# A change to a kernel

A Trainium2 kernel in Tile. Each change is traced through the code before it is run; then its result is given, and at the end why.

## The inputs

From the reference program:

~~~python
D_MODEL = 1024
BATCH = 1
SEQ = 512
DEPTH = 2
N_MIXERS = 2
N_ATTN_LAYERS = (DEPTH + 1) // 2
N_SSM_LAYERS = DEPTH // 2
HEAD_DIM = 64
ATTN_HEADS = D_MODEL // HEAD_DIM
ATTN_GROUPS = ((128, 1), (512, 4), (2048, 16))
N_ATTN_GROUPS = len(ATTN_GROUPS)
ATTN_WIDTH = ATTN_HEADS * HEAD_DIM
QKV_WIDTH = N_ATTN_GROUPS * 3 * ATTN_WIDTH
ALIBI_MAX_BIAS = 8.0
NEG_INF = -1e30
SSM_WIDTH = D_MODEL
SSM_GROUP_CH = 16
SSM_GROUPS = SSM_WIDTH // SSM_GROUP_CH
SSM_STATE = 64
SSM_DIRS = 2
SSM_DT_MIN = 1e-3
SSM_DT_MAX = 1e-1
FFN_HIDDEN = -(-8 * D_MODEL // (3 * 256)) * 256
NORM_EPS = 1e-6
kernel_name = "hybrid_dilated_attn_s5_encoder"
_drawn_inputs = setup_inputs
def setup_inputs(seed: int = 0) -> dict:
    key = jax.random.key(seed)
    ks = jax.random.split(key, 22)
    f32 = jnp.float32
    na, ns = N_ATTN_LAYERS, N_SSM_LAYERS
    g, p, c = SSM_GROUPS, SSM_STATE, SSM_GROUP_CH
    resid = (2 * DEPTH) ** -0.5
    def normal(k, shape, scale):
        return jax.random.normal(k, shape, f32) * scale
    def gain(k, shape):
        return 1.0 + 0.05 * jax.random.normal(k, shape, f32)
    return {
        "x": normal(ks[0], (BATCH, SEQ, D_MODEL), 1.0),
        "attn_norm": gain(ks[1], (na, D_MODEL)),
        "w_qkv": normal(ks[2], (na, D_MODEL, QKV_WIDTH), D_MODEL ** -0.5),
        "w_attn_out": normal(ks[3], (na, ATTN_WIDTH, D_MODEL), ATTN_WIDTH ** -0.5 * resid),
        "ssm_norm": gain(ks[4], (ns, D_MODEL)),
        "w_ssm_in": normal(ks[5], (ns, D_MODEL, SSM_WIDTH), D_MODEL ** -0.5),
        "a_re": -0.5 + 0.05 * jax.random.uniform(ks[6], (ns, SSM_DIRS, g, p), f32, -1.0, 1.0),
        "a_im": math.pi * jnp.arange(p, dtype=f32) + 0.05 * normal(ks[7], (ns, SSM_DIRS, g, p), 1.0),
        "log_dt": jax.random.uniform(ks[8], (ns, SSM_DIRS, g), f32,
                                     math.log(SSM_DT_MIN), math.log(SSM_DT_MAX)),
        "b_re": normal(ks[9], (ns, SSM_DIRS, g, p, c), (2 * c) ** -0.5),
        "b_im": normal(ks[10], (ns, SSM_DIRS, g, p, c), (2 * c) ** -0.5),
        "c_re": normal(ks[11], (ns, SSM_DIRS, g, c, p), p ** -0.5),
        "c_im": normal(ks[12], (ns, SSM_DIRS, g, c, p), p ** -0.5),
        "d_skip": normal(ks[13], (ns, SSM_WIDTH), 1.0),
        "w_glu": normal(ks[14], (ns, SSM_WIDTH, 2 * D_MODEL), SSM_WIDTH ** -0.5 * resid),
        "ffn_norm": gain(ks[15], (DEPTH, D_MODEL)),
        "w_ffn_in": normal(ks[16], (DEPTH, D_MODEL, 2 * FFN_HIDDEN), D_MODEL ** -0.5),
        "w_ffn_out": normal(ks[17], (DEPTH, FFN_HIDDEN, D_MODEL), FFN_HIDDEN ** -0.5 * resid),
        "final_norm": gain(ks[18], (D_MODEL,)),
    }
def setup_inputs(seed=0):
    import zlib
    import numpy as np
    out = dict(_drawn_inputs(seed))
    spreads = {}
    factors = {'attn_norm': 5.09,
     'ssm_norm': 32.164,
     'a_re': 200.0,
     'a_im': 2.877,
     'log_dt': 2.951,
     'b_re': 12.016,
     'b_im': 12.035,
     'c_re': 11.878,
     'c_im': 11.79,
     'ffn_norm': 4.906}
    for name, (base, spread) in spreads.items():
        noise = np.random.default_rng([zlib.crc32(name.encode()), seed]).standard_normal(out[name].shape)
        drawn = base * np.exp(spread * noise) if base else spread * noise
        out[name] = __import__('jax').numpy.asarray(drawn.astype(out[name].dtype))
    for name, factor in factors.items():
        out[name] = (out[name] * factor).astype(out[name].dtype)
    return out
~~~

## The kernel

This version passes the check below. Parts that the changes do not touch are left out, as marked.

~~~python
from contextlib import ExitStack
import numpy as np
import concourse.bass as bass
import concourse.tile as tile
from concourse import mybir
F32 = mybir.dt.float32
F32R = mybir.dt.float32r
ACTF = mybir.ActivationFunctionType
ALU = mybir.AluOpType
PSUM = bass.MemoryType.PSUM
P = 128
S = 512
D = 1024
KT = D // P
# ... lines 15 to 21 left out
def consts():
# ... lines 23 to 26 left out
    for v, b in enumerate((0, 1, 3)):
        tq = 128 * b + 4 * (q % 32) + q // 32
        for T in range(2):
# ... lines 30 to 47 left out
    part = np.arange(128)
    dmask = (part[:, None] % 32 == np.arange(16)[None, :]).astype(np.float32)
# ... lines 50 to 54 left out
    return ap.bitcast(F32)
class WStream:
    def __init__(self, k, units, swap, pool, la, sa):
        self.k, self.units, self.swap, self.pool, self.la, self.sa = k, units, swap, pool, la, sa
        self.nl = self.ns = self.n = 0
        self.raw, self.hl = {}, {}
        self.lo_engine = k.nc.vector
    def load_to(self, n):
        nc = self.k.nc
# ... lines 64 to 70 stand in the diff
            else:
                w = t[:, 0:ap.shape[1] * ap.shape[2]].rearrange("p (a b) -> p a b", a=ap.shape[1])
                nc.sync.dma_start(out=w, in_=ap)
            self.raw[self.nl] = w
            self.nl += 1
    def split_to(self, n):
        nc = self.k.nc
        while self.ns <= min(n, len(self.units) - 1):
            w = self.raw.pop(self.ns)
            a, b = w.shape[1], w.shape[2]
            hi = self.pool.tile([P, 1024], F32R, tag="whi", name="whi")
            lo = self.pool.tile([P, 1024], F32R, tag="wlo", name="wlo")
            hv, lv = (t[:, 0:a * b] for t in (hi, lo))
            wv = w.rearrange("p a b -> p (a b)")
            if self.ns in self.swap:
                src = w.rearrange("p a (g c) -> p a c g", c=16)
                h4, l4 = (t.rearrange("p (a c g) -> p a c g", a=a, c=16) for t in (hv, lv))
                nc.scalar.activation(out=h4, in_=src, func=ACTF.Copy)
                self.lo_engine.tensor_tensor(out=l4, in0=src, in1=fv(h4), op=ALU.subtract)
            else:
                nc.scalar.activation(out=hv, in_=wv, func=ACTF.Copy)
                self.lo_engine.tensor_tensor(out=lv, in0=wv, in1=fv(hv), op=ALU.subtract)
            self.hl[self.ns] = tuple(t.rearrange("p (a b) -> p a b", a=a) for t in (hv, lv))
            self.ns += 1
    def get(self, ahead=None):
        n = self.n
        self.n += 1
        self.load_to(n + self.la)
        self.split_to(n + (self.sa if ahead is None else ahead))
        return self.hl.pop(n)
class Bg:
# ... lines 102 to 106 left out
    def span(self, pieces, main_ns):
        self.flush()
        self.q = list(pieces)
        self.ratio = sum(c for c, _ in pieces) / main_ns * 1.02 if pieces else 0.0
        self.credit = 0.0
    def tick(self, ns):
# ... lines 113 to 115 left out
        while self.q and self.credit >= self.q[0][0] * 0.5:
            c, f = self.q.pop(0)
            self.credit -= c
            f()
    def flush(self):
        while self.q:
            self.q.pop(0)[1]()
# ... lines 123 to 125 left out
    def tile(self, shape, dt, tag, name):
        pool, tag = self.pools[self.n % len(self.pools)]
        self.n += 1
        return pool.tile(shape, dt, tag=tag, name=name)
class Later:
    def __init__(self, engine, ops):
        self.engine, self.ops = engine, ops
    def __getattr__(self, name):
        f = getattr(self.engine, name)
        return lambda *a, **kw: self.ops.append(lambda: f(*a, **kw))
class Tables:
    LOG2E = 1.4426950408889634
    MAGIC = 12582912.0
    def __init__(self, k, a, cst, ident, pool, dram, rho):
        self.nc, self.a, self.ident, self.pool = k.nc, a, ident, pool
        self.rho, self.spare = rho, []
        self.tags = [("Z", 1920), ("Tn", 1024), ("B", 1024), ("Tt", 1024), ("ph", 1024), ("tm", 512), ("tm2", 512)]
# ... lines 143 to 148 left out
    def scratch(self, n, cols):
        if not self.spare:
            tag, size = self.tags.pop()
            t = self.pool.tile([P, size], F32, tag=tag, name="sp_" + tag)
            self.spare = [t[:, i:i + 512] for i in range(0, size - 511, 512)]
        return self.spare.pop()[:, 0:cols]
    def t(self, n, shape, bufs=1, tag=None):
        return self.pool.tile([P] + list(shape), F32, tag=tag or n, name=n, bufs=bufs)
# ... lines 157 to 164 left out
    def exp(self, x, out, em1=None):
        V = self.V
        n = list(x.shape[1:])
# ... lines 168 to 170 left out
        V.tensor_scalar(out=xc, in0=x, scalar1=-87.0, scalar2=88.0, op0=ALU.max, op1=ALU.min)
        V.tensor_scalar(out=nf, in0=xc, scalar1=self.LOG2E, scalar2=self.MAGIC, op0=ALU.mult, op1=ALU.add)
        V.tensor_scalar(out=nf, in0=nf, scalar1=self.MAGIC, scalar2=None, op0=ALU.subtract)
        V.scalar_tensor_tensor(out=r, in0=nf, scalar=-0.693359375, in1=xc, op0=ALU.mult, op1=ALU.add)
        V.scalar_tensor_tensor(out=r, in0=nf, scalar=2.12194440e-4, in1=r, op0=ALU.mult, op1=ALU.add)
        f = [1.0, 1.0 / 2, 1.0 / 6, 1.0 / 24, 1.0 / 120, 1.0 / 720, 1.0 / 5040]
        V.tensor_scalar(out=p, in0=r, scalar1=f[6], scalar2=None, op0=ALU.mult)
# ... lines 178 to 180 left out
        V.tensor_scalar(out=ii, in0=nf, scalar1=127.0, scalar2=8388608.0, op0=ALU.add, op1=ALU.mult)
# ... lines 182 to 185 left out
        V.scalar_tensor_tensor(out=out, in0=p, scalar=1.0, in1=p2, op0=ALU.add, op1=ALU.mult)
    def sincos(self, x, s, c, cm1):
        V = self.V
# ... lines 189 to 193 left out
        V.tensor_scalar(out=k_, in0=x, scalar1=1.0 / two_pi, scalar2=self.MAGIC, op0=ALU.mult, op1=ALU.add)
        V.tensor_scalar(out=k_, in0=k_, scalar1=self.MAGIC, scalar2=None, op0=ALU.subtract)
        V.scalar_tensor_tensor(out=r, in0=k_, scalar=-P1, in1=x, op0=ALU.mult, op1=ALU.add)
        V.scalar_tensor_tensor(out=r, in0=k_, scalar=-P2, in1=r, op0=ALU.mult, op1=ALU.add)
        V.scalar_tensor_tensor(out=r, in0=k_, scalar=-P3, in1=r, op0=ALU.mult, op1=ALU.add)
        V.tensor_scalar(out=r, in0=r, scalar1=0.25, scalar2=None, op0=ALU.mult)
        V.tensor_tensor(out=y2, in0=r, in1=r, op=ALU.mult)
        fs = [-1.0 / 6, 1.0 / 120, -1.0 / 5040, 1.0 / 362880]
        fc = [-1.0 / 2, 1.0 / 24, -1.0 / 720, 1.0 / 40320, -1.0 / 3628800]
        V.tensor_scalar(out=p, in0=y2, scalar1=fs[3], scalar2=None, op0=ALU.mult)
        for f in fs[2::-1]:
            V.scalar_tensor_tensor(out=p, in0=p, scalar=f, in1=y2, op0=ALU.add, op1=ALU.mult)
        V.scalar_tensor_tensor(out=s, in0=p, scalar=1.0, in1=r, op0=ALU.add, op1=ALU.mult)
        V.tensor_scalar(out=p, in0=y2, scalar1=fc[4], scalar2=None, op0=ALU.mult)
        for f in fc[3::-1]:
            V.scalar_tensor_tensor(out=p, in0=p, scalar=f, in1=y2, op0=ALU.add, op1=ALU.mult)
        V.tensor_scalar(out=c, in0=p, scalar1=1.0, scalar2=None, op0=ALU.add)
# ... lines 211 to 215 left out
    def loads(self):
        nc, a = self.nc, self.a
        self.ld = self.pool.tile([64, 2, 2, 64], F32, name="ld")
        for i, n in enumerate(("a_re", "a_im")):
# ... lines 220 to 222 left out
        for d in range(2):
            nc.sync.dma_start(out=self.ldt[64 * d:64 * d + 64, :],
                                in_=bass.AP(tensor=lg.tensor, offset=lg.offset + 64 * d, ap=[[0, 64], [1, 64]]))
# ... lines 226 to 231 left out
    def params(self):
        nc = self.nc
        ops = []
        V = self.V = Later(nc.vector, ops)
        ps = self.psb.tile([P, 2, 64], F32, tag="b", name="aps2")
# ... lines 237 to 239 left out
        are, aim, dt = (ps_[:, 64 * i:64 * i + 64] for i in range(3))
# ... lines 241 to 244 left out
        V.tensor_tensor(out=zz[:, 0:64], in0=are, in1=dt, op=ALU.mult)
        V.tensor_scalar(out=zz[:, 64:128], in0=zz[:, 0:64], scalar1=8.0, scalar2=None, op0=ALU.mult)
        ez, em = self.t("ez", [128]), ps_[:, 320:448]
        self.exp(zz, ez, em)
        V.tensor_copy(self.rho, ez[:, 64:128])
        th = self.scratch("th", 448)
        V.tensor_tensor(out=th[:, 0:64], in0=aim, in1=dt, op=ALU.mult)
        for i in range(6):
            V.tensor_scalar(out=th[:, 64 * i + 64:64 * i + 128], in0=th[:, 0:64], scalar1=float(8 << i), scalar2=None, op0=ALU.mult)
        self.sn, self.cs = self.t("sn", [448]), self.t("cs", [448])
        cm = self.scratch("cm", 448)
        self.sincos(th, self.sn, self.cs, cm)
# ... lines 257 to 263 stand in the diff
        V.tensor_tensor(out=lm1, in0=lm1, in1=cm[:, 0:64], op=ALU.add)
        V.tensor_tensor(out=iv, in0=are, in1=are, op=ALU.mult)
        V.tensor_tensor(out=t2, in0=aim, in1=aim, op=ALU.mult)
        V.tensor_tensor(out=iv, in0=iv, in1=t2, op=ALU.add)
        V.reciprocal(out=iv, in_=iv)
        self.f = self.t("ff", [2, 64])
        li = pw[1][:, 0, :]
        for i, (x1, y1, x2, y2, op) in enumerate(((lm1, are, li, aim, ALU.add), (li, are, lm1, aim, ALU.subtract))):
            o = self.f[:, i, :]
            V.tensor_tensor(out=o, in0=x1, in1=y1, op=ALU.mult)
            V.tensor_tensor(out=t2, in0=x2, in1=y2, op=ALU.mult)
            V.tensor_tensor(out=o, in0=o, in1=t2, op=op)
# ... lines 276 to 279 left out
        b2 = [x.to_broadcast([P, 2, 64]) for x in q(2, 3)]
        self.cmul(V, *q(3, 5), *q(1, 3), *b2, tv[:, 0:2])
        b4 = [x.to_broadcast([P, 4, 64]) for x in q(4, 5)]
        self.cmul(V, *q(5, 9), *q(1, 5), *b4, tv)
        self.pin, self.pout = self.t("pin", [8, 2, 64]), self.t("pout", [8, 2, 64])
        for i in range(2):
# ... lines 286 to 290 left out
            def back(l, n):
                return bass.AP(tensor=v.tensor, offset=v.offset + 64 * l, ap=[list(v.ap[0]), [-64, n], [1, 64]])
# ... lines 293 to 295 left out
    def start(self):
        nc = self.nc
        self.Z = self.t("Z", [2, 4, 15, 16])
        nc.gpsimd.memset(self.Z, 0.0)
        self.bb = self.t("bb", [2, 144])
        nc.gpsimd.memset(self.bb[:, :, 128:144], 0.0)
    def load_T(self, T):
# ... lines 303 to 305 left out
        for i, (b, c) in enumerate((("b_re", "c_re"), ("b_im", "c_im"))):
# ... lines 307 to 310 left out
    def elem_C(self, T):
        nc = self.nc
        bt, ct = self.z[T]
        ps = self.psb.tile([P, 2, 128], F32, tag="b", name="cps")
# ... lines 315 to 317 left out
        nc.scalar.activation(out=self.C.rearrange("p i g c -> p i (g c)"), in_=ps, func=ACTF.Copy)
    def elem_ph(self, T, i):
# ... lines 320 to 325 left out
        base = [x[:, c0:c0 + 8].rearrange("p (g o) -> p g o", o=1).to_broadcast([P, 8, n]) for x in (self.cs, self.sn)]
        self.cmul(G, ph[:, 0, :, n:2 * n], ph[:, 1, :, n:2 * n], ph[:, 0, :, 0:n], ph[:, 1, :, 0:n], *base,
                  self.t("phT", [8, 32])[:, :, 0:n])
    def bc(self, w, i, g0):
        v = w[:, :, i, g0:g0 + 4].rearrange("p l (g o) -> p g l o", o=1)
        return v.to_broadcast([P, 4, 8, 16])
    def ch(self, x):
        return x.rearrange("p g (o c) -> p g o c", o=1).to_broadcast([P, 4, 8, 16])
    def elem_b(self, T):
        V = self.nc.vector
        bt = self.z[T][0]
        f = [self.f[:, i, 8 * T:8 * T + 8].rearrange("p (g o) -> p g o", o=1).to_broadcast([P, 8, 16]) for i in range(2)]
# ... lines 338 to 370 left out
        ps = self.psb.tile([P, 2, 2, 128], F32, tag="b", name="tps")
# ... lines 372 to 375 left out
    def band(self, T, s):
        nc = self.nc
        ps = self.psb.tile([P, 240], F32, tag="b", name="eps")
        for i in range(2):
            for k_ in range(4):
                g = 4 * s + k_
                nc.tensor.matmul(ps[32 * k_:32 * k_ + 32, :], self.bb[:, i, 16 * g:16 * g + 32],
                                 self.Z[:, i, k_].rearrange("p d c -> p (d c)"), start=(i == 0), stop=(i == 1))
        E = self.t("E", [240])
        nc.scalar.activation(out=E, in_=ps, func=ACTF.Copy)
# ... lines 386 to 395 left out
    def store_e(self, T, s):
        for k_ in range(4):
            e = self.E[32 * k_:32 * k_ + 16, :]
            self.nc.sync.dma_start(out=self.MD[T][:, :, 4 * s + k_, :].rearrange("l c x -> c l x"),
                                   in_=bass.AP(tensor=e.tensor, offset=e.offset, ap=[list(e.ap[0]), [16, 8], [1, 128]]))
    def pieces(self):
# ... lines 402 to 407 left out
        r.append((0, self.start))
        r.insert(0, (500, lambda: self.load_T(0)))
        for T in range(KT):
            for s in range(2):
                u = []
                if s == 0:
                    u += [(1000, lambda T=T: (self.elem_C(T), self.elem_b(T)))]
                    if T + 1 < KT:
                        u.append((500, lambda T=T: self.load_T(T + 1)))
# ... lines 417 to 422 left out
                u.append((500, lambda T=T, s=s: self.store_out(T, s)))
                u.append((2500, lambda T=T, s=s: self.band(T, s)))
                u.append((500, lambda T=T, s=s: self.store_in(T, s)))
                if s == 1:
                    u.append((500, lambda T=T: self.store_ph(T)))
                u.append((1000, lambda T=T, s=s: self.store_e(T, s)))
                r += u
        return r
def build(tc, a, out):
# ... lines 432 to 439 left out
    units = []
    def qk_units(p, lo=0, hi=7):
        order = [(0, 0), (0, 1), (1, 0), (1, 1), (2, 0), (2, 1), (0, 2)]
        for g, s in order[lo:hi]:
            units.append(col(wq, g * 3072 + s * 1024 + p * 128))
    def v_units(blk):
        for g in (1, 2):
            for half in range(2):
                units.append(col(wq, g * 3072 + 2048 + blk * 256, 256, half * 4, 4))
# ... lines 449 to 455 left out
    for m in range(KT):
        units.append(col(a["w_attn_out"][0], m * 128))
    def ffn_in_units(l, lo, hi):
        for j in range(lo, hi):
            units.append(col(a["w_ffn_in"][l], j * 128))
            units.append(col(a["w_ffn_in"][l], HID + j * 128))
    HALF = HT // 2
    for half in range(2):
        ffn_in_units(0, half * HALF, (half + 1) * HALF)
        for m in range(KT):
            units.append(col(a["w_ffn_out"][0], m * 128, 128, half * HALF, 8))
            units.append(col(a["w_ffn_out"][0], m * 128, 128, half * HALF + 8, HALF - 8))
    swap = range(len(units), len(units) + KT)
# ... lines 469 to 481 stand in the diff
            units.append(a["w_ffn_out"][1][kp * 256:(kp + 1) * 256, fh * 512:(fh + 1) * 512].rearrange("(k p) f -> p k f", p=P))
    with ExitStack() as ctx:
        left = ctx.enter_context(tc.tile_pool(name="const", bufs=1, side="left"))
        wpool = ctx.enter_context(tc.tile_pool(name="w", bufs=3, side="left"))
        right = ctx.enter_context(tc.tile_pool(name="hT", bufs=1, side="right"))
        ctx.enter_context(tc.manual_schedule())
        ws = WStream(k, units, swap, wpool, 3, 2)
        cst = left.tile([P, NCONST], F32, name="cst")
# ... lines 490 to 502 left out
        def norm_tile(pool, i, m, src_psum=None):
            src = hT[m] if src_psum is None else src_psum
            hi = pool.tile([P, S], F32R, tag=f"hi{m}", name=f"xhi{m}")
            lo = pool.tile([P, S], F32R, tag=f"lo{m}", name=f"xlo{m}")
            nc.scalar.activation(out=hi, in_=src, func=ACTF.Copy, scale=gains[:, gcol[i], m:m + 1])
            nc.vector.scalar_tensor_tensor(out=lo, in0=src, scalar=gains[:, gcol[i], m:m + 1], in1=fv(hi),
                                           op0=ALU.mult, op1=ALU.subtract)
            return hi, lo
        I32 = mybir.dt.int32
        GUESS = 1597463007.0 - 2.0 ** 22 - 2.0 ** 30
        def rs_col(ms, r):
            y = left.tile([P, 4], F32, name="ny", bufs=2)
            t = left.tile([P, 4], F32, name="nt", bufs=2)
            nc.vector.tensor_scalar(out=y, in0=ms, scalar1=-0.5 / D, scalar2=-0.5 * EPS, op0=ALU.mult, op1=ALU.add)
# ... lines 517 to 522 left out
        def rs_bcast(pspool, tag, r, rsB):
            ps = pspool.tile([P, S], F32, tag=tag, name="rsps")
            for q in range(4):
                nc.tensor.matmul(ps[:, q * 128:(q + 1) * 128], r[:, q:q + 1].to_broadcast([P, P]), ident,
                                 start=True, stop=True)
            nc.scalar.activation(out=rsB, in_=ps, func=ACTF.Copy)
        xs = ExitStack()
        Xp = xs.enter_context(tc.tile_pool(name="X", bufs=1, side="right"))
# ... lines 531 to 534 left out
        at, atp = ExitStack(), ExitStack()
        ap_ = at.enter_context(tc.tile_pool(name="attn", bufs=1, side="left"))
        pss = atp.enter_context(tc.tile_pool(name="pss", bufs=2, space=PSUM))
# ... lines 538 to 548 left out
        for c in range(4):
# ... lines 550 to 553 left out
            xin.append(t)
            if c == 1:
                ws.load_to(0)
        ws.load_to(2)
        for g, r0 in ((a["ssm_norm"], 0), (a["ffn_norm"], 8)):
            nc.sync.dma_start(out=grow[1][r0:r0 + 8 * g.shape[0], :], in_=g.rearrange("n (k p) -> (n k) p", p=P))
        nc.sync.dma_start(out=cst[:, 0:1024], in_=a["const"][:, 0:1024])
        nc.scalar.activation(out=cols[:, 60:61], in_=ones, func=ACTF.Exp)
# ... lines 562 to 571 left out
        def first_mm(kts, parts):
# ... lines 573 to 625 left out
        def gemm_a(X, dst, wl=None, ks=range(KT), start=True, stop=True, hook=None):
            hi, lo = wl if wl is not None else ws.get()
            ks = list(ks)
            for kt in ks:
                if hook and kt == hook[0]:
                    hook[1]()
                for j, (w, x) in enumerate(((hi, X[kt][0]), (hi, X[kt][1]), (lo, X[kt][0]))):
                    nc.tensor.matmul(dst, w[:, kt, :], x, start=(start and kt == ks[0] and j == 0),
                                     stop=(stop and kt == ks[-1] and j == 2))
                bg.tick(3 * MM)
# ... lines 636 to 711 left out
        def emit_v(blk):
            for g in (1, 2):
                V = ap_.tile([P, 4, 4, 2, 64], F32R, tag=f"VB{g}", name=f"VB{g}")
                ps = [psg.tile([P, 2, 256], F32, tag="g", name="vps") for _ in range(2)]
                wl = [ws.get(), ws.get(ahead=1)]
                for rp in range(2):
                    for half in range(2):
                        hi, lo = wl[half]
# ... lines 720 to 770 left out
        def sc2(p, rp):
            cc = [head(2 * p + e) for e in range(2)]
            q = qk[p]
            pp = [pss.tile([P, 2, 256], F32, tag="s", name="sps") for e in range(2)]
            for j in range(2):
                r = 2 * rp + j
                cs = slice(r * 128, (r + 1) * 128)
                for i, (nq, nk) in enumerate((("q2", "k2"), ("q3", "k3"))):
                    for e in range(2):
                        rows = slice(64 * e, 64 * e + 64)
# ... lines 781 to 878 left out
        def W(h):
# ... lines 880 to 904 left out
        def sq_add(m, acc):
            sq = Yp.tile([P, S], F32, tag="sq", name="sq", bufs=1)
# ... lines 907 to 911 left out
        def rs_begin(acc, pool, tag):
            ps = pool.tile([P, S], F32, tag=tag, name="msps")
            for r in range(4):
                nc.tensor.matmul(ps[:, r:r + 1], acc[:, r * 128:(r + 1) * 128], ones, start=True, stop=True)
            r_ = left.tile([P, 4], F32, tag="rcol", name="rcol", bufs=2)
            rs_col(ps[:, 0:4], r_)
            return r_
        def rs_end(r_, pool, tag):
            rB = left.tile([P, S], F32, tag="rsB", name="rsB2", bufs=1)
# ... lines 921 to 923 left out
        def xo(m, eng):
            hi = Xp.tile([P, S], F32R, tag=f"hi{m}", name=f"ohi{m}")
            lo = Xp.tile([P, S], F32R, tag=f"lo{m}", name=f"olo{m}")
# ... lines 927 to 935 left out
        first = []
        bg.span(tailp, 4 * (KT - 1) * 3 * MM - 3500)
        for m in range(4):
            wl = ws.get(ahead=min(1, 3 - m))
# ... lines 940 to 950 left out
            if m + 3 < 4:
# ... lines 952 to 954 left out
                wl = [wk[:, l:l + 1, :] for l in range(2)]
# ... lines 956 to 958 left out
        for wl, ps in first:
# ... lines 960 to 962 left out
        Yp = ctx.enter_context(tc.tile_pool(name="Y", bufs=1, side="left"))
        f0 = ExitStack()
        acc = Yp.tile([P, S], F32, tag="acc", name="acc", bufs=1)
# ... lines 966 to 968 left out
        tabs = Tables(k, a, cst, ident, tb, dram, left.tile([P, 64], F32, name="rho"))
        tabs.loads()
        total = (KT - 5) * 24 * MM - 48 * MM + 2 * (HALF * 2 * 24 + KT * HALF * 3) * MM * 0.925
        Y = []
        for m in range(KT):
# ... lines 974 to 988 left out
            Y.append(norm_tile(Yp, 1, m))
            sq_add(m, acc)
        os_.close()
        xs.close()
        def ffn_in(hp, ep, psp, X, st, lo_, hi_, off, hid, pool_mult):
            def evac(j, gp, up):
                rB = st["rB"]
                g = ep.tile([P, S], F32, tag="g", name="g", bufs=2)
                u = ep.tile([P, S], F32, tag="u", name="u", bufs=2)
                nc.vector.tensor_tensor(out=g, in0=gp, in1=rB, op=ALU.mult)
                nc.scalar.activation(out=g, in_=g, func=ACTF.Silu)
                nc.vector.tensor_tensor(out=u, in0=up, in1=rB, op=ALU.mult)
                eng = nc.gpsimd if pool_mult else nc.vector
                eng.tensor_tensor(out=u, in0=u, in1=g, op=ALU.mult)
                hi = hp.tile([P, S], F32R, tag=f"hh{j - off}", name="hh")
                lo = hp.tile([P, S], F32R, tag=f"hl{j - off}", name="hl")
                nc.scalar.activation(out=hi, in_=u, func=ACTF.Copy)
                nc.vector.tensor_tensor(out=lo, in0=u, in1=fv(hi), op=ALU.subtract)
                hid[j] = (hi, lo)
            late = []
            for j in range(lo_, hi_):
                gp = psp.tile([P, S], F32, tag="f", name="gps2")
                if st["rB"] is None and not late:
                    up = psp.tile([P, S], F32, tag="f", name="ups")
                    both = [(ws.get(ahead=1), gp), (ws.get(ahead=1), up)]
                    bg.hold = True
                    for wl, o in both:
                        gemm_a(X, o, wl=wl, ks=range(KT - 1), stop=False)
                    r_ = rs_begin(*st["acc"])
                    for wl, o in both:
                        gemm_a(X, o, wl=wl, ks=[KT - 1], start=False)
                    bg.hold = False
                    late.append((j, gp, up))
                    continue
                def finish():
                    st["rB"] = rs_end(r_, *st["acc"][1:])
                    evac(*late.pop())
                gemm_a(X, gp, hook=(2, finish) if late else None)
                up = psp.tile([P, S], F32, tag="f", name="ups")
                gemm_a(X, up)
                evac(j, gp, up)
        def silu_state(acc, pool, tag):
            return {"rB": None, "acc": (acc, pool, tag)}
        hp0 = f0.enter_context(tc.tile_pool(name="hid0", bufs=1, side="right"))
        e0 = f0.enter_context(tc.tile_pool(name="e0", bufs=1, side="right"))
        st = silu_state(acc, psb, "b")
        hid = {}
        Z = []
        acc2 = Yp.tile([P, S], F32, tag="acc", name="acc2", bufs=1)
        ld = {}
        tbx2 = []
        def load_tab(T, *names):
            for n in names:
                shape, src = {"Ti": ([8, 2, 128], tabs.TinD[T]), "ph": ([2, S], tabs.PhD[T]), "Bt": ([2, 8, 128], tabs.BD[T]),
                              "Mt": ([8, 128], tabs.MD[T].rearrange("l c g x -> (l c) g x"))}[n]
                t = tbx2[0].tile([P] + shape, F32, tag=n, name=n, bufs=2)
                nc.sync.dma_start(out=t, in_=src)
                ld.setdefault(T, {})[n] = t
        stx = ExitStack()
        for half in range(2):
            ffn_in(hp0, e0, psf, Y, st, half * HALF, (half + 1) * HALF, half * HALF, hid, False)
            for m in range(KT):
                ps = psf.tile([P, S], F32, tag="f", name="fps")
                hs_ = [hid[half * HALF + i] for i in range(HALF)]
                gemm_a(hs_[:8], ps, stop=False)
                gemm_a(hs_[8:], ps, ks=range(HALF - 8), start=False)
                if half == 0:
                    nc.vector.tensor_tensor(out=hT[m], in0=ps, in1=hT[m], op=ALU.add)
                else:
                    t = e0.tile([P, S], F32, tag="g", name="hn", bufs=2)
                    nc.vector.tensor_tensor(out=t, in0=ps, in1=hT[m], op=ALU.add)
                    nc.scalar.activation(out=hT[m].rearrange("p (h r j) -> p r h j", h=2, r=4),
                                         in_=t.rearrange("p (r j h) -> p r h j", h=2, r=4), func=ACTF.Copy)
                    Z.append(norm_tile(Yp, 2, m))
                    sq_add(m, acc2)
                if half == 1 and m == 3:
                    bg.span([], 1)
                    tbx.close()
                    tbx2.append(stx.enter_context(tc.tile_pool(name="stab", bufs=1, side="left")))
                if half == 1 and m >= 3 and m < 7:
                    load_tab((m - 3) // 2, *(("Mt", "Bt"), ("Ti", "ph"))[m % 2])
        f0.close()
        gs.close()
        s0 = ExitStack()
        sp = s0.enter_context(tc.tile_pool(name="ssm", bufs=1, side="right"))
        pV = s0.enter_context(tc.tile_pool(name="psV", bufs=1, space=PSUM))
        pY = s0.enter_context(tc.tile_pool(name="psY", bufs=2, space=PSUM))
        pT = s0.enter_context(tc.tile_pool(name="psT", bufs=1, space=PSUM))
        p1 = s0.enter_context(tc.tile_pool(name="ps1", bufs=2, space=PSUM))
        Us = [sp.tile([P, 576], F32, name=f"U{i}")[:, 0:528].rearrange("p (g j) -> p g j", g=8) for i in range(3)]
        for t in Us:
            nc.vector.memset(t[:, :, 0:1], 0.0)
# ... lines 1081 to 1088 stand in the diff
            Ti = ld[T]["Ti"]
            U = Us[T % 3]
# ... lines 1091 to 1104 stand in the diff
            rho = rr[T % 2].rearrange("p g j -> p (g j)")
            V = vt.pop(T)
            Vr, Vi = (V[:, i].rearrange("p g j -> p (g j)") for i in range(2))
            tl = lambda n, b=1: sp.tile([P, S], F32, tag=n, name=n, bufs=b)
            W = []
            for A_, B_, op in ((Vr, Vi, ALU.add), (Vi, Vr, ALU.subtract)):
                t1, t2 = tl("t1", 2), tl("t2", 2)
                nc.vector.tensor_tensor(out=t1, in0=A_, in1=C, op=ALU.mult)
                nc.vector.tensor_tensor(out=t2, in0=B_, in1=Sn, op=ALU.mult)
                nc.gpsimd.tensor_tensor(out=t1, in0=t1, in1=t2, op=op)
                W.append(t1)
# ... lines 1116 to 1136 stand in the diff
        yT = {}
        def s_out(T, q):
            Bt, Mt = ld[T]["Bt"], ld[T]["Mt"]
            U = Us[T % 3]
            if q == 0:
                yps[T] = pY.tile([P, 4, 8, 16], F32, tag="y", name="yps")
            y = yps[T]
            R = xs_[T]
            for i in range(3):
                for gp in range(2):
                    g = q + 4 * gp
                    o = y[64 * gp:64 * gp + 64, q].rearrange("p l c -> p (l c)")
                    if i == 0:
                        nc.tensor.matmul(o, U[:, g, 1:65], Mt[:, g, :], start=True, stop=False)
                    else:
                        nc.tensor.matmul(o, R[i - 1][:, g, :], Bt[:, i - 1, g, :], start=False, stop=(i == 2))
        def s_gelu(T):
            if T % 2 == 0:
                ysb[T // 2] = sp.tile([P, 8, 2, 4, 16], F32, tag="ys", name="ys", bufs=1)
            nc.scalar.activation(out=ysb[T // 2][:, :, T % 2], in_=yps.pop(T).rearrange("p q l c -> p l q c"),
                                 func=ACTF.Gelu_apprx_tanh)
        def s_tr(t2):
            yt = pT.tile([P, 8, 2, 64], F32, tag="yt", name="yt")
            for l in range(8):
                nc.tensor.transpose(yt[:, l].rearrange("p g j -> p (g j)"),
                                    ysb[t2][:, l].rearrange("p t q c -> p (t q c)"), ident)
            for gp in range(2):
                hi = sp.tile([P, 8, 64], F32R, name=f"yh{t2}{gp}")
                lo = sp.tile([P, 8, 64], F32R, name=f"yl{t2}{gp}")
                nc.scalar.activation(out=hi, in_=yt[:, :, gp, :], func=ACTF.Copy)
                nc.vector.tensor_tensor(out=lo, in0=yt[:, :, gp, :], in1=fv(hi), op=ALU.subtract)
                yT[2 * t2 + gp] = tuple(x.rearrange("p l j -> p (l j)") for x in (hi, lo))
        def V_pieces(T):
            s_rho(T)
            p = [(350, lambda g=g: s_v(T, g)) for g in range(8)]
            c, f = p[-1]
            return p[:-1] + [(c, lambda: (f(), s_scan(T)))]
        def O_pieces(T):
            p = [(846, lambda q=q: s_out(T, q)) for q in range(4)]
            c, f = p[-1]
            r = p[:-1] + [(c, lambda: (f(), s_gelu(T)))]
            return r
        def run(pieces):
            for c, f in pieces:
                f()
        us = {}
        def s_u(T, ps, rB):
            us[T] = sp.tile([P, S], F32, tag="u", name="u", bufs=2)
            nc.vector.tensor_tensor(out=us[T], in0=ps, in1=rB, op=ALU.mult)
        def s_move(T, lo_=0, hi_=8):
            for l in range(lo_, hi_):
                nc.sync.dma_start(out=Us[T % 3][112 - 16 * l:128 - 16 * l, :, 1:65], in_=us[T][:, 64 * l:64 * l + 64])
        ws.lo_engine = nc.gpsimd
        late = []
        for T in range(KT):
            if T == 2:
                ps = pT.tile([P, 8, 2, 64], F32, tag="yt", name="sps2")[:, 0:4].rearrange("p a b c -> p (a b c)")
            else:
# ... lines 1195 to 1214 stand in the diff
                s_move(T)
            run(V_pieces(T - 2))
            load_tab(T, "Ti")
            if T > 2:
                load_tab(T - 1, "ph")
                run(O_pieces(T - 3))
                s_move(T)
                load_tab(T - 1, "Mt", "Bt")
                if T % 2 == 0:
                    late.append((0, lambda T=T: s_tr((T - 3) // 2)))
        ws.lo_engine = nc.vector
        early = []
        def glu_early(pool, tag, ks=range(6), hook=None, **kw):
            wl = ws.get(**kw)
# ... lines 1229 to 1250 stand in the diff
        def glu_mm(pool, tag):
# ... lines 1252 to 1266 stand in the diff
            nc.vector.tensor_tensor(out=hT[m], in0=hT[m], in1=sg, op=ALU.add)
            X3.append(norm_tile(Yp, 3, m))
            sq_add(m, acc3)
        s0.close()
        stx.close()
        f1 = ExitStack()
        e1 = f1.enter_context(tc.tile_pool(name="e1", bufs=1, side="left"))
        hp1 = f1.enter_context(tc.tile_pool(name="hid1", bufs=1, side="left"))
# ... lines 1275 to 1278 left out
        hrow = [e1.tile([P, D], F32, name=f"hr{q}") for q in range(4)]
        def h_tr(q, half):
            ps = pB.tile([P, S], F32, tag=f"t{q}", name="hps")
            for i in range(4):
                m = half * 4 + i
                nc.tensor.transpose(ps[:, i * 128:(i + 1) * 128], hT[m][:, q * 128:(q + 1) * 128], ident)
            nc.scalar.activation(out=hrow[q][:, half * 512:half * 512 + 512], in_=ps, func=ACTF.Copy)
# ... lines 1286 to 1290 left out
        gfin = [Yp.tile([P, S], F32, tag=tg, name="gfin", bufs=1) for tg in ("acc", "sq")]
        for i in range(2):
            nc.scalar.dma_start(out=gfin[i], in_=bass.AP(tensor=fn.tensor, offset=fn.offset + i * S, ap=[[0, P], [1, S]]))
        ssum = cols[:, 32:40].rearrange("p (q h) -> p q h", q=4)
        ov = out.rearrange("(j l) d -> l j d", l=8)
        def fin_half(q, fh, ps):
            hv = hrow[q][:, fh * 512:fh * 512 + 512]
            nc.vector.tensor_tensor(out=hv, in0=ps, in1=hv, op=ALU.add)
            sq = e1.tile([P, S], F32, tag="g", name="fsq", bufs=2)
            nc.scalar.activation(out=sq, in_=hv, func=ACTF.Square, accum_out=ssum[:, q, fh:fh + 1])
            if fh == 0:
                nc.gpsimd.tensor_tensor(out=hv, in0=hv, in1=gfin[0], op=ALU.mult)
        def fin_tok(q):
            sc = cols[:, 40 + 8 * (q % 2):48 + 8 * (q % 2)]
            y, r_, t = (sc[:, i:i + 1] for i in range(3))
            nc.vector.scalar_tensor_tensor(out=y, in0=ssum[:, q, 1:2], scalar=-0.5 / D, in1=ssum[:, q, 0:1],
# ... lines 1307 to 1313 left out
            nc.scalar.activation(out=h0, in_=h0, func=ACTF.Copy, scale=r_)
# ... lines 1315 to 1318 left out
        for fh in range(2):
            pool_, tg = ((pA, ["f"] * 4), (pB, ["t0", "t1", "t2", "t3"]))[fh]
            ps = [pool_.tile([P, S], F32, tag=tg[q], name="ops2") for q in range(4)]
            def mms(q, w, kp):
                for kk in range(2):
                    kt = 2 * kp + kk
                    xh, xl = (x[:, q * 128:(q + 1) * 128] for x in hid[kt])
                    for j, (x, ww) in enumerate(((xh, w[0]), (xh, w[1]), (xl, w[0]))):
# ... lines 1327 to 1329 left out
            for kp in range(NK - last):
                w = ws.get()
                for q in range(4):
                    mms(q, w, kp)
            if last:
                wl = [ws.get() for _ in range(last)]
                for q in range(4):
                    for i in range(last):
                        mms(q, wl[i], NK - last + i)
                    fin_half(q, 1, ps[q])
                    fin_tok(q)
            else:
                for q in range(4):
                    fin_half(q, 0, ps[q])
                nc.vector.tensor_scalar(out=ssum[:, :, 0], in0=ssum[:, :, 0], scalar1=-0.5 / D, scalar2=-0.5 * EPS,
# ... lines 1345 to 1348 left out
def kernel(**inputs):
# ... lines 1350 to 1357 left out
    out = nc.dram_tensor("out", (S, D), F32, kind="ExternalOutput").ap()
# ... lines 1359 to 1362 left out
~~~

## The check

Each version is built for the chip and then run in the instruction-level simulator with its race detector on. The run must end, and the outputs must be finite and agree with the reference within bounds. A version can fail by a data race, a semaphore race, a deadlock, NaN or inf, wrong values, a read of memory that it has not written, or a refusal by the build. The simulator fills memory that was never written with NaN and refuses most reads of bytes that still belong to an earlier tile. Tile gives a tile its slot at its first write; tiles of one tag take their slots in the order in which the code first writes them, while other ready work may be reordered; a deadlock over slots is found when the kernel is built.

## Change 1, to the kernel above

~~~diff
--- before.py
+++ after.py
@@ -64,7 +64,12 @@
         while self.nl <= min(n, len(self.units) - 1):
             ap = self.units[self.nl]
             t = self.pool.tile([P, 1024], F32, tag="wraw", name="wraw")
-            if isinstance(ap, list):
+            if isinstance(ap, list) and len(ap[0]) == 4:
+                w = t.rearrange("p (a b) -> p a b", a=4)
+                for rows, g, part, src in ap:
+                    nc.sync.dma_start(out=w[rows].rearrange("p (c d) b -> p c d b", d=2)[:, :, g, part * 128:part * 128 + 128],
+                                      in_=src)
+            elif isinstance(ap, list):
                 w = t.rearrange("p (a b) -> p a b", a=KT)
                 for rows, g, src in ap:
                     nc.sync.dma_start(out=w[rows].rearrange("p (c d) b -> p c d b", d=2)[:, :, g, :], in_=src)
@@ -257,7 +262,6 @@
         pw = [self.scratch(n, 512).rearrange("p (l g) -> p l g", l=8) for n in ("pwr", "pwi")]
         V.tensor_tensor(out=pw[0][:, 0, :], in0=ez[:, 0:64], in1=self.cs[:, 0:64], op=ALU.mult)
         V.tensor_tensor(out=pw[1][:, 0, :], in0=ez[:, 0:64], in1=self.sn[:, 0:64], op=ALU.mult)
-        V.tensor_scalar(out=self.sn[64:128, :], in0=self.sn[64:128, :], scalar1=-1.0, scalar2=None, op0=ALU.mult)
         t1 = self.scratch("pt1", 512)
         t1, t2, iv, lm1 = t1[:, 0:256], t1[:, 256:320], t1[:, 320:384], t1[:, 384:448]
         V.tensor_tensor(out=lm1, in0=em[:, 0:64], in1=self.cs[:, 0:64], op=ALU.mult)
@@ -469,13 +473,25 @@
     for m in range(KT):
         units.append(col(a["w_ssm_in"][0], m * 128))
     glu = a["w_glu"][0]
-    for m in range(KT):
+    def glu_full(m):
         for part in range(2):
             f0 = part * D + m * 128
             units.append([(slice(64 * u, 64 * u + 64), g,
                            bass.AP(tensor=glu.tensor, offset=glu.offset + (128 * u + 64 * g) * 2 * D + f0,
                                    ap=[[2 * D, 64], [256 * 2 * D, 4], [1, 128]]))
                           for u in range(2) for g in range(2)])
+    def glu_half(m, half):
+        units.append([(slice(64 * u, 64 * u + 64), g, part,
+                       bass.AP(tensor=glu.tensor, offset=glu.offset + (512 * half + 128 * u + 64 * g) * 2 * D + part * D + m * 128,
+                               ap=[[2 * D, 64], [256 * 2 * D, 2], [1, 128]]))
+                      for u in range(2) for g in range(2) for part in range(2)])
+    LATE = range(4, KT)
+    for m in LATE:
+        glu_half(m, 0)
+    for m in range(4):
+        glu_full(m)
+    for m in LATE:
+        glu_half(m, 1)
     ffn_in_units(1, 0, HT)
     for fh in range(2):
         for kp in range(HT // 2):
@@ -1081,8 +1097,7 @@
             nc.vector.memset(t[:, :, 65:66], 0.0)
         rr = [sp.tile([P, 8, 64], F32, name=f"rr{i}") for i in range(2)]
         for t in rr:
-            nc.vector.memset(t[0:64, :, 0:1], 0.0)
-            nc.vector.memset(t[64:128, :, 63:64], 0.0)
+            nc.vector.memset(t[:, :, 0:1], 0.0)
         xs_ = {}
         vt = {}
         def s_v(T, g):
@@ -1091,14 +1106,14 @@
             if g == 0:
                 vt[T] = pV.tile([P, 2, 8, 64], F32, tag="V", name="V")
             V = vt[T]
+            us_ = (U[:, g, 0:64], bass.AP(tensor=U.tensor, offset=U.offset + 66 * g + 65, ap=[list(U.ap[0]), [-1, 64]]))
             for ri in range(2):
                 for d in range(2):
-                    nc.tensor.matmul(V[64 * d:64 * d + 64, ri, g, :], Ti[:, g, ri, 64 * d:64 * d + 64],
-                                     U[:, g, 2 * d:2 * d + 64], start=(g == 0), stop=(g == 7))
+                    nc.tensor.matmul(V[64 * d:64 * d + 64, ri, g, :], Ti[:, g, ri, 64 * d:64 * d + 64], us_[d],
+                                     start=(g == 0), stop=(g == 7))
         def s_rho(T):
             v = tabs.rho[:, 8 * T:8 * T + 8].rearrange("p (g o) -> p g o", o=1)
-            for rows, js in ((slice(0, 64), slice(1, 64)), (slice(64, 128), slice(0, 63))):
-                nc.scalar.activation(out=rr[T % 2][rows, :, js], in_=v[rows].to_broadcast([64, 8, 63]), func=ACTF.Copy)
+            nc.scalar.activation(out=rr[T % 2][:, :, 1:64], in_=v.to_broadcast([P, 8, 63]), func=ACTF.Copy)
         def s_scan(T):
             ph = ld[T]["ph"]
             C, Sn = ph[:, 0, :], ph[:, 1, :]
@@ -1116,21 +1131,25 @@
             Q = []
             for i in range(2):
                 q = W[i]
-                nc.vector.tensor_tensor_scan(out=q[0:64], data0=rho[0:64], data1=W[i][0:64], initial=0.0,
-                                             op0=ALU.mult, op1=ALU.add)
-                def rev(t):
-                    t = t[64:128]
-                    return bass.AP(tensor=t.tensor, offset=t.offset + S - 1, ap=[list(t.ap[0]), [-1, S]])
-                nc.vector.tensor_tensor_scan(out=rev(q), data0=rev(rho), data1=rev(W[i]), initial=0.0,
-                                             op0=ALU.mult, op1=ALU.add)
+                nc.vector.tensor_tensor_scan(out=q, data0=rho, data1=W[i], initial=0.0, op0=ALU.mult, op1=ALU.add)
                 Q.append(q)
-            R = []
+            xx[T] = []
             for i, (A_, B_, op) in enumerate(((Q[0], Q[1], ALU.subtract), (Q[1], Q[0], ALU.add))):
-                x, t2 = tl(f"x{i}"), tl("t2", 2)
+                x, t2 = Yp.tile([P, S], F32, tag=("sq", "acc")[i], name="xx", bufs=1), tl("t2", 2)
                 nc.vector.tensor_tensor(out=x, in0=A_, in1=C, op=ALU.mult)
                 nc.vector.tensor_tensor(out=t2, in0=B_, in1=Sn, op=ALU.mult)
                 nc.gpsimd.tensor_tensor(out=x, in0=x, in1=t2, op=op)
-                R.append(x.rearrange("p (g j) -> p g j", g=8))
+                xx[T].append(x)
+        xx = {}
+        def s_R(T):
+            R = []
+            for i, x in enumerate(xx.pop(T)):
+                r = sp.tile([P, 8, 64], F32, tag=f"x{i}", name=f"x{i}", bufs=1)
+                nc.scalar.activation(out=r[0:64], in_=x[0:64].rearrange("p (g j) -> p g j", g=8), func=ACTF.Copy)
+                b = x[64:128]
+                nc.scalar.activation(out=r[64:128], func=ACTF.Copy,
+                                     in_=bass.AP(tensor=b.tensor, offset=b.offset + 63, ap=[list(b.ap[0]), [64, 8], [-1, 64]]))
+                R.append(r)
             xs_[T] = R
         yps = {}
         ysb = {}
@@ -1195,20 +1214,25 @@
                 ps = p1.tile([P, S], F32, tag="f", name="sps2")
             if T == 0:
                 ps0, r0 = ps, []
-                gemm_a(Z, ps, hook=(7, lambda: r0.append(rs_begin(acc2, pY, "y"))))
+                gemm_a(Z, ps)
                 continue
             if T == 1:
+                ps1 = ps
+                gemm_a(Z, ps, hook=(2, lambda: r0.append(rs_begin(acc2, pY, "y"))))
+                continue
+            if T == 2:
                 def first():
                     r0.append(rs_end(r0.pop(), pY, "y"))
-                    s_u(0, ps0, r0[0])
-                    s_move(0)
-                gemm_a(Z, ps, hook=(3, first))
+                    for i, p_ in enumerate((ps0, ps1)):
+                        s_u(i, p_, r0[0])
+                        s_move(i)
+                gemm_a(Z, ps, hook=(1, first))
                 rB = r0[0]
-                s_u(1, ps, rB)
-                s_move(1)
-                continue
-            gemm_a(Z, ps)
+            else:
+                gemm_a(Z, ps)
             run(late)
+            if T > 2:
+                s_R(T - 3)
             late = []
             s_u(T, ps, rB)
             if T == 2:
@@ -1229,22 +1253,35 @@
             ps = pool.tile([P, S], F32, tag=tag, name="pe")
             gemm_a(yT, ps, wl=wl, ks=ks, stop=False, hook=hook)
             early.append((wl, ps))
-        glu_early(p1, "f", ks=range(4), ahead=1)
+        parts = {}
+        def glu_part(m):
+            hi, lo = ws.get()
+            for part in range(2):
+                ps = p1.tile([P, S], F32, tag="f", name="pe")
+                gemm_a(yT, ps, wl=tuple(w[:, :, part * 128:part * 128 + 128] for w in (hi, lo)), ks=range(4))
+                t = Yp.tile([P, S], F32, tag=("hi", "lo")[part] + str(m), name="gpart")
+                nc.scalar.activation(out=t, in_=ps, func=ACTF.Copy)
+                parts[m, part] = t
+        ws.lo_engine = nc.gpsimd
+        s_R(KT - 3)
         run(V_pieces(KT - 2))
-        ws.lo_engine = nc.gpsimd
-        ws.split_to(ws.n + 1)
-        ws.lo_engine = nc.vector
         load_tab(KT - 1, "ph")
+        glu_part(LATE[0])
         run(O_pieces(KT - 3))
         load_tab(KT - 1, "Mt", "Bt")
-        glu_early(p1, "f", ks=range(4), ahead=1, hook=(2, lambda: s_tr(2)))
+        glu_part(LATE[1])
+        s_R(KT - 2)
         run(V_pieces(KT - 1))
+        glu_part(LATE[2])
+        s_tr(2)
         run(O_pieces(KT - 2))
-        for wl, ps in early:
-            gemm_a(yT, ps, wl=wl, ks=(4, 5), start=False, stop=False)
-        glu_early(pY, "y", ks=range(2), ahead=0)
+        ws.lo_engine = nc.vector
+        glu_part(LATE[3])
+        s_R(KT - 1)
         run(O_pieces(KT - 1))
-        gemm_a(yT, early[2][1], wl=early[2][0], ks=range(2, 6), start=False, stop=False, hook=(4, lambda: s_tr(KT // 2 - 1)))
+        glu_early(p1, "f", ahead=1)
+        s_tr(KT // 2 - 1)
+        glu_early(p1, "f", ahead=1)
         Yl = [yT[q] for q in range(KT)]
         acc3 = Yp.tile([P, S], F32, tag="acc", name="acc3", bufs=1)
         X3 = []
@@ -1252,15 +1289,25 @@
             if early:
                 wl, ps = early.pop(0)
                 gemm_a(Yl, ps, wl=wl, ks=range(6, KT), start=False)
-                if len(early) == 2:
-                    ws.split_to(ws.n)
+                if early:
+                    ws.split_to(ws.n + 1)
             else:
                 ps = pool.tile([P, S], F32, tag=tag, name="pg")
                 gemm_a(Yl, ps)
             return ps
         for m in range(KT):
-            pa = glu_mm(pY, "y")
-            pg = glu_mm(p1, "f")
+            if m in LATE:
+                wl, pp = ws.get(), []
+                for part in range(2):
+                    ps = (pY, p1)[part].tile([P, S], F32, tag="yf"[part], name="pg")
+                    gemm_a(Yl[4:], ps, wl=tuple(w[:, :, part * 128:part * 128 + 128] for w in wl), ks=range(4))
+                    t = parts.pop((m, part))
+                    nc.vector.tensor_tensor(out=t, in0=ps, in1=t, op=ALU.add)
+                    pp.append(t)
+                pa, pg = pp
+            else:
+                pa = glu_mm(pY, "y")
+                pg = glu_mm(p1, "f")
             sg = sp.tile([P, S], F32, tag="u", name="sg", bufs=2)
             nc.scalar.activation(out=sg, in_=pg, func=ACTF.Sigmoid)
             nc.vector.tensor_tensor(out=sg, in0=pa, in1=sg, op=ALU.mult)
~~~

### Trace

**Step 1. The hunks in order.**
- `load_to`: a new branch for 4-tuple lists, with view `[P,4,256]` on tag `wraw`.
- `params`: the negation of `sn[64:128]` is removed.
- `units`: 4 first halves (m=4..7), 8 full units (m=0..3), 4 second halves.
- `rr`: zero now in column 0 for all partitions.
- `s_v`: the d=1 moving operand is a reversed raw AP on U.
- `s_rho`: one activation over 128 partitions.
- `s_scan`: one forward scan; x goes to Yp tags `sq` and `acc`; the new `s_R` copies to sp tags `x0`/`x1`.
- T loop: `rs_begin` moves to T=1, `rs_end` and both early moves go to T=2, and `s_R(T-3)` is added.
- Tail: `glu_part` four times with Yp tags `hi4..lo7`, then two `glu_early`.
- GLU loop: the LATE branch adds the stored part.

**Step 2. Half unit layout.** For `len(ap[0]) == 4`, the destination `[:, :, g, part*128:...]` is `[64,2,128]`, and the source counts are 64, 2, 128. Eight pieces of 64×2×128 make 131072 elements, which is 128×1024, so no byte of the tile stays unwritten. Local kt=2c+g holds channel 512·half+256c+128u+64g+row. The full unit has kt=2c+g at 256c+128u+64g, so global kt = 4·half + local. The last source row for half=1 is 512+256+128+64+63=1023, in bounds. `glu_part` uses yT[0..3], and LATE uses `Yl[4:]` with ks 0..3. These agree.

**Step 3. Does consumption order match the unit order?** Number the first half unit 0. `glu_part` four times takes 0–3. `glu_early` twice takes 4 and 5 (m=0, parts 0 and 1). `glu_mm` for m=1..3 takes 6–11, and LATE takes 12–15. That is sixteen units, as before, so the FFN stream stays aligned.

**Step 4. Weight slots, 3 per tag.** `glu_part(4)`: n=0, load to 3, split to 2; slot 2 follows unit -1, whose gemm is emitted. `glu_part(7)`: n=3, split to 5, in the slot of unit 2, done. First `glu_early(ahead=1)`: n=4, no split, load 7 over raw 4, already split. Second: n=5, split 6 over unit 3, which is finished; load 8 over raw 5, split. Units 4, 5 and 6 now fill all three slots. `glu_mm` finishes unit 4, one early entry remains, and `ws.split_to(ws.n + 1)` gives 7 over 4. The second pop finishes 5 without a split. m=1: n=6, split 8 over 5. No split precedes the last read of its old slot, so there is no slot cycle.

**Step 5. The reversed input.** U has 66 columns per group. `offset + 66 * g + 65` with step -1 and count 64 reads columns 65..2; the old slice was 2..65. For g=7 it covers 527 down to 464, inside the 528 used columns. Column 65 is zeroed by the memset and column 0 by its partner. Dim 0 keeps the tensor's own partition step, as the Trainium skill's SBUF page requires. That page gives no ban on a negative later step; the TensorE page's fast-weight-load row names negative column steps for weights, and no limit on the moving operand's step is stated. The AP names U.tensor, so dependencies on the moves can be tracked as for the old raw `rev` APs.

**Step 6. Phase and recurrence.** The old backward form used W_j=V_j·e^{+iθj}, a reverse scan, then e^{-iθj}. With j'=63-j, the new form W=V'·e^{-iθj'}, forward scan, e^{+iθj'} gives the same Σ r^k e^{iθk}V_{j+k}. This needs positive `sn` in both halves, and the negation is gone. `pw` was taken from `sn` before the old negation, so it keeps its value. Other readers of `sn` in printed lines: only `elem_ph`. Some of its lines are left out. The reset must fall on j'=0 for both halves; `memset(t[:, :, 0:1], 0.0)` does that and `s_rho` fills 1..63. Every byte of `rr` is written.

**Step 7. `s_R`.** The rows 64:128 AP starts at +63 with `[64,8],[-1,64]`: output (g,j) reads 64g+63-j, highest 511, lowest 0. That restores j order for `R[i-1][:, g, :]`. Rows 0:64 copy straight. All of r is written. ACT reads and writes SBUF, which is legal.

**Step 8. Do `sq`/`acc` collide with the norm tiles?** `acc2` is last read by `rs_begin` in T=1, and the first x is written by `s_scan(0)` in T=2. Then s_R(0), V(1) in T=3; a middle trip, T=5, has s_R(2), V(3); T=7 has s_R(4), V(5). Tail: s_R(5), V(6), s_R(6), V(7), s_R(7). Each scan follows the previous `s_R`. `acc3` comes after s_R(7). Tags `x0`/`x1`: s_R(5) follows O(4), s_R(6) follows O(5), s_R(7) follows O(6). Each O(T) follows s_R(T).

**Step 9. The first three T trips.** ps0 and ps1 take both p1 slots; T=2 uses pT. At kt=1 of T=2, `first` runs `rs_end`, then s_u(0), s_move(0), s_u(1), s_move(1). `u` has two slots, and us[2] reuses us[0] after its moves. T=3 takes ps0's slot, already read. `r0` holds the `rs_begin` result from T=1 before the pop, and rB is bound before `s_u(2, ...)`. The hook's matmuls go to pY banks, apart from the open group.

**Step 10. Readiness of yT.** s_tr(0) runs in T=5's `late`, s_tr(1) in T=7's, so yT[0..3] exist for the first `glu_part`. s_tr(2) follows O(5), so yT[4], yT[5] exist for `glu_early` with ks 0..5. `ys` has one slot: gelu(6) in O(6) comes after s_tr(2). s_tr(3) follows O(7), before `Yl` is formed. Early groups then take kt 6 and 7.

**Step 11. PSUM and parts.** p1 has two slots; each `glu_part` fills and evacuates both. The two early groups hold both until m=0 is consumed, while m=0 needs no fresh tile. Banks: V 2, y 2, yt 2, f 2, eight in all, unchanged. Parts occupy `hi4..lo7`; their previous tiles Z are last read by T=7's gemm, earlier. In LATE, t is read by sigmoid and the product before `norm_tile(Yp, 3, m)` reuses the slots. Sizes are equal (2 KiB), and the F32 parts are never fed to an F32R matmul. The add has one PSUM input and one SBUF input.

**Step 12. Table loads.** Post-loop ph7 is loaded after V(6), into ph5's slot, whose scan is done; Mt/Bt 7 after O(5). V(7) follows both. ACT and GpSimd queues follow the emitted order, and each producer is emitted before its reader; with the slot orders traced in the steps above, no cycle is seen.

**Step 13. Weighing.** No fault was found. The riskiest access is the reversed U operand, bounded by `U.offset + 66 * g + 65` with 64 steps of -1; next is the reuse of `acc`/`sq`, closed by `s_R` being emitted before each following `V_pieces`. What remains open is the unseen part of `elem_ph` and builder tolerance of the negative matmul step. The forecast is a pass.

Verdict before the run: it passes the check (chance of passing: 86 in 100).

### Result

The version passed the check. It also gave the right result on a Trainium2 chip.

## Why change 1 passed

A near version deadlocked:

~~~text
DeadlockException: Deadlock detected!
Tile xx_10932 (needed by I-10934, InstTensorTensor from kernel.py::1139) is waiting for a slot of tag 'sq' of pool 'Y' (bufs=1); all of that tag's slots are held by xx_10756.
Tile wraw_11102 (needed by I-11103, InstDMACopy from kernel.py::75) is waiting for a slot of tag 'wraw' (without tag= or offset=, a tile's tag is its name) of pool 'w' (bufs=3); all of that tag's slots are held by wraw_10847, wraw_10942, wraw_11031.
If the tiles on a line above must be live at the same time, raise bufs= for their tag or give some of them another tag.
  line 1402, in kernel: with tile.TileContext(nc) as tc:
~~~

From that version to this one:

~~~diff
--- before.py
+++ after.py
@@ -1192,5 +1192,4 @@
             return p[:-1] + [(c, lambda: (f(), s_scan(T)))]
         def O_pieces(T):
-            s_R(T)
             p = [(846, lambda q=q: s_out(T, q)) for q in range(4)]
             c, f = p[-1]
@@ -1233,4 +1232,6 @@
                 gemm_a(Z, ps)
             run(late)
+            if T > 2:
+                s_R(T - 3)
             late = []
             s_u(T, ps, rB)
@@ -1263,4 +1264,5 @@
                 parts[m, part] = t
         ws.lo_engine = nc.gpsimd
+        s_R(KT - 3)
         run(V_pieces(KT - 2))
         load_tab(KT - 1, "ph")
@@ -1269,4 +1271,5 @@
         load_tab(KT - 1, "Mt", "Bt")
         glu_part(LATE[1])
+        s_R(KT - 2)
         run(V_pieces(KT - 1))
         glu_part(LATE[2])
@@ -1275,4 +1278,5 @@
         ws.lo_engine = nc.vector
         glu_part(LATE[3])
+        s_R(KT - 1)
         run(O_pieces(KT - 1))
         glu_early(p1, "f", ahead=1)
~~~

The easiest break is the single-slot home of the scan output. `s_scan` writes `x` to `Yp.tile([P, S], F32, tag=("sq", "acc")[i], name="xx", bufs=1)`, and only `s_R` reads it afterwards. `s_scan(T+1)` can therefore take the slot only once `s_R(T)` has read the old tile; with `s_R(T)` emitted first, it cannot stand in its queue behind work that waits for that scan. In the loop, `s_R(T - 3)` stands before `run(V_pieces(T - 2))`. In the tail, `s_R(KT - 3)` precedes `run(V_pieces(KT - 2))`, and `s_R(KT - 2)` precedes `run(V_pieces(KT - 1))`.

The near version called `s_R(T)` first thing in `O_pieces(T)`, which runs after `V_pieces(T + 1)`. In the tail, `s_scan(7)` asked for `sq` before `s_R(6)` had read the old tile, and `s_R(6)` stood on ACT behind `s_tr(2)`, whose DVE part was queued behind `s_scan(7)`. The message shows this: `xx_10932`, needed by an InstTensorTensor, waits on `sq`, held by `xx_10756`. That this pair is scan 7 and scan 6 is likely, not stated.

The `wraw` line is likely a consequence: the splits that release raw weight tiles sit behind the blocked work.

The rule, from the message and the given slot behaviour, is that a bufs=1 tag's next first write needs all reads of the previous tile to be done, so none of those reads may depend on, or stand in an engine's fixed queue behind, work that waits for that write; placing them before it avoids this. The data path also holds: the reversed input, the forward scan and the flip back in `s_R` agree.

The trace in hindsight. The forecast was right. Step 8 decided it: it listed s_R before each V for the first, a middle and the last trips, which is exactly the order the near version lacked. The recount agrees: 131072 elements, row 1023, columns 527 to 464, sixteen units, eight banks. Step 6 rested partly on the left-out lines of `elem_ph`. The passes in the simulator and on a Trainium2 chip settle both open doubts for this use: the sign of `sn` there, and the negative step of the matmul's moving operand, on which the Trainium skill's PSUM and TensorE pages give no limit.

To carry over. When a result is moved into a bufs=1 tag shared by successive iterations of a software pipeline, list the emission order of each writer against the last reader of the previous tile, in the loop and in the tail.
